# A change to a kernel

A Trainium2 kernel in raw Bass. Each change is traced through the code before it is run; then its result is given, and at the end why.

## The inputs

From the reference program:

~~~python
D_MODEL = 1024
BATCH = 1
SEQ = 256
DEPTH = 2
N_MIXERS = 2
SB_HEADS = 16
SB_HEAD_DIM = D_MODEL // SB_HEADS
SB_BLOCK = 128
RET_HEADS = 4
RET_QK_DIM = D_MODEL // RET_HEADS
RET_V_DIM = 2 * D_MODEL // RET_HEADS
RET_CHUNK = 128
ROPE_BASE = 10000.0
MLP_HIDDEN = 4 * D_MODEL
RMS_EPS = 1e-6
GN_EPS = 1e-6
N_SB_LAYERS = (DEPTH + N_MIXERS - 1) // N_MIXERS
N_RET_LAYERS = DEPTH // N_MIXERS
F32 = jnp.float32
N_A_LAYERS = DEPTH // 2
N_B_LAYERS = DEPTH - N_A_LAYERS
EPS = 1e-6
NEG_INF = -1e30
ROPE_THETA = 10000.0
GLA_HEADS = 4
GLA_DK = D_MODEL // (2 * GLA_HEADS)
GLA_DV = D_MODEL // GLA_HEADS
GLA_GATE_RANK = 16
GLA_TAU = 16.0
GLA_CHUNK = 64
GLA_IN = 2 * GLA_HEADS * GLA_DK + 2 * GLA_HEADS * GLA_DV + GLA_GATE_RANK
NSA_HEADS = 16
NSA_KV_HEADS = 4
NSA_GROUP = NSA_HEADS // NSA_KV_HEADS
NSA_HEAD_DIM = D_MODEL // NSA_HEADS
CMP_BLOCK = 32
CMP_STRIDE = 16
CMP_HIDDEN = 4 * NSA_HEAD_DIM
SEL_BLOCK = 64
SEL_TOPK = 16
WINDOW = 512
NSA_QCHUNK = 32
FFN_DIM = 2816
def setup_inputs(seed=0):
    out = dict(first_inputs(seed))
    for name, value in second_inputs(seed + 1).items():
        if name != "x":
            out[name + "_2"] = value
    return out
def setup_inputs(seed=0):
    import zlib
    import numpy as np
    out = dict(_drawn_inputs(seed))
    spreads = {}
    factors = {'norm_ffn_2': 3.129,
     'gla_norm_2': 4.837,
     'kv_norm_2': 8.0,
     'cmp_pe_k_2': 64.0,
     'cmp_pe_v_2': 64.0,
     'ffn_conv_b_2': 3.095,
     'norm_final_2': 8.678}
    for name, (base, spread) in spreads.items():
        noise = np.random.default_rng([zlib.crc32(name.encode()), seed]).standard_normal(out[name].shape)
        drawn = base * np.exp(spread * noise) if base else spread * noise
        out[name] = __import__('jax').numpy.asarray(drawn.astype(out[name].dtype))
    for name, factor in factors.items():
        out[name] = (out[name] * factor).astype(out[name].dtype)
    return out
~~~

## The kernel

This version passes the check below. Parts that the changes do not touch are left out, as marked.

~~~python
import numpy as np
import concourse.bass as bass
from concourse import mybir
F32 = mybir.dt.float32
F32R = mybir.dt.float32r
I32 = mybir.dt.int32
ALU = mybir.AluOpType
ACT = mybir.ActivationFunctionType
AX = mybir.AxisListType
T = 256
D = 1024
P = 128
TT = T // P
KT = D // P
# ... lines 15 to 53 left out
G_NSA = 161
G_END = 212
ARENA = 17408
def build(nc, ws, small, narrow, tables, decay, rows, x_in, out):
    from contextlib import ExitStack
    ctx = ExitStack()
    with ctx:
# ... lines 61 to 68 left out
        y_hi, y_lo = sb("y_hi", [P, KT, T], F32R), sb("y_lo", [P, KT, T], F32R)
# ... lines 70 to 77 left out
        ps = ctx.enter_context(nc.psum_tensor("ps", [P, 8, 512], F32))
# ... lines 79 to 94 left out
        rt_scale, scale = region(12288, T), region(17024, T)
# ... lines 96 to 130 left out
        ns_kd = region(0, 2, NSA_KV, T)
        ns_raw = region(2048, 2, NSA_KV, T)
        ns_s4 = [region(2048 + 768 * s, 2, 384) for s in range(3)] + [region(15104, 2, 384)]
        ns_slot = [0, 1, 2, 0, 1, 2, 0, 3, 1, 2, 0, 3, 1, 2, 0, 3]
        ns_s = [ns_s4[s] for s in ns_slot]
        ns_before = [max([j for j in range(it) if ns_slot[j] == ns_slot[it]], default=None) for it in range(16)]
        ns_kvs = region(4352, 2, 2, T)
        ns_x = region(5376, 2, 16, 60)
        ns_p = [region(4352 + 768 * s, 2, 384) for s in range(4)]
        ns_k, ns_t1 = region(7424, 2, 2, T), region(8448, 2, 2, T)
        ns_vbd = region(7424, 2, 8, 64)
        ns_cs, ns_cp = region(8448, TT, 16, CMP), region(8960, 4, P)
        ns_v = region(9472, TT, 512)
        ns_q, ns_qr = region(10496, KT, T), region(12544, KT, T)
        ns_t2 = [region(14592, 2, T), region(15616, 2, T)]
        ns_gt, ns_pre = region(15104, T), region(15104, 2, T)
        ns_h = region(15616, 4, 2, 64)
        ns_kc = region(16128, NSA_KV, 2 * CMP)
        ns_hv = region(16256, 2, 2, P)
        ns_gate = region(16768, TT, 48)
        ns_m, ns_l, ns_f = (region(16960 + 16 * j, 4, 2, 2) for j in range(3))
        ns_cm, ns_cl = region(16896, TT, 16), region(16928, TT, 16)
        ns_xhf, ns_xlf = (x[:, :, :].rearrange("p a t -> p (a t)") for x in (x_hi, x_lo))
# ... lines 154 to 159 stand in the diff
        tab_in, row_in = sem("tables_loaded"), sem("row_loaded")
        weights_in = [sem(f"weights_in{s}") for s in range(RAW)]
        hi_ready, lo_ready = sem("piece_hi"), sem("piece_lo")
        done = sem("piece_done")
        n_ready = sem("narrow_split")
        ss_ready, ms_ready, rstd_ready = sem("sumsq_ready"), sem("meansq_ready"), sem("rstd_ready")
        xs_ready, xt_done = [sem(f"xs_ready{c}") for c in range(2)], sem("norm_transposed")
        fold_ready, out_gained = sem("rstd_folded"), sem("output_gained")
        scale_done, scale_ready = sem("token_scale_spread"), sem("token_scale_ready")
        gains_ready, ones_ready = sem("gains_ready"), sem("ones_ready")
        xT_hi, xT_lo = sem("xT_hi"), sem("xT_lo")
        h_ready = sem("h_ready")
        pow_ready = sem("power_ready")
        act_step, dve_step = sem("act_step"), sem("dve_step")
        stored = sem("stored")
        def bank(u):
            return u if u < 2 else 4 + u % 4
# ... lines 177 to 182 stand in the diff
            def __init__(self, g0, chunks, dn, ahead, slots, closing):
                self.g0, self.chunks, self.dn, self.ahead, self.slots = g0, chunks, dn, ahead, slots
                self.closing = closing
            def up(self, c):
                return self.g0 + 2 * c + self.dn * max(c - self.ahead, 0)
            def down(self, c):
                return self.g0 + 2 * min(c + self.ahead + 1, self.chunks) + self.dn * c
            def tiles(self, c):
                n = 2 * self.dn
                return [n * (c % self.slots) + i for i in range(n)]
            def run(self, up, down):
                for c in range(self.chunks + self.ahead):
                    if c < self.chunks:
                        up(c)
                    if c >= self.ahead:
                        down(c - self.ahead)
        mlp_h = [Hidden(g, MLP_C, 2, 1, 2, 1) for g in G_MLP]
        ffn_h = [Hidden(g, FFN_C, 1, 3, 4, 2) for g in G_FFN]
        H_AT = [0, 4, 8, 12, 16, 18, 22, 26, 30, 34]
        XT_OF = {0: 0, 1: 1, 2: 2, 3: 3, 5: 4, 6: 5, 7: 6, "7b": 7, 8: 8}
        SCALE_OF = {0: 0, 2: 1, 5: 2, 6: 3, 7: 4, 8: 5}
        GAIN_OF = {0: 0, 1: 1, 2: 2, 3: 3, 5: 4, 6: 5, 7: 6, "7b": 7, 8: 8}
        sb_qk, ret_freed, gla_qk = sem("sb_qk"), sem("ret_freed"), sem("gla_qk")
        sb_v_in, ret_vg, gla_vr = sem("sb_values"), sem("ret_values_gates"), sem("gla_values_gates")
        gla_low_in, gla_alpha = sem("gla_low"), sem("gla_alpha")
        nsa_v_in, nsa_kv, nsa_raw_in = sem("nsa_values"), sem("nsa_kv_scaled"), sem("nsa_raw")
# ... lines 209 to 327 left out
        def _(pool):
# ... lines 329 to 405 left out
            for i in range(2):
                pool.wait_ge(nsa_kv, 3 + i)
                gp.tensor_tensor(ns_t1[:, i, :, :], ns_k[:, i, :, :], rcos, ALU.mult).then_inc(nsa_cos_product, 1)
            def ns_cos(u):
                pool.wait_ge(nsa_q_in, u + 1)
                v = slice(2 * u, 2 * u + 2)
                gp.tensor_tensor(ns_qr[:, v, :], ns_q[:, v, :], rcos, ALU.mult).then_inc(nsa_cos_product, 1)
            ns_cos(0)
            for it in range(16):
                pool.wait_ge(nsa_coef, it + 1)
                for t in range(2):
                    v = ns_s[it][:, :, P * t:P * t + P * (t + 1)]
                    f = ns_f[:, it % 4, :, t:t + 1].broadcast_to([P, 2, P * (t + 1)])
                    r = gp.tensor_tensor(v, v, f, ALU.mult)
                r.then_inc(nsa_p, 1)
                if it in (3, 4, 5):
                    ns_cos(it - 2)
            norm_power(8)
            norm_power(9)
        @block.tensor
        def _(pe):
            mm = nc.tensor.matmul
            def keep_clock(count, b=7):
                for _ in range(count):
                    mm(ps[:, b, :], ident, sm[:, 0:512], start=True, stop=True, skip_group_check=True)
            def turn_over(n, t, base=4, part=range(KT)):
# ... lines 432 to 438 stand in the diff
                    r = nc.tensor.transpose(ps[:, base + k // 2, t * T + (k % 2) * P:t * T + (k % 2 + 1) * P],
                                            h[:, t, k * P:(k + 1) * P], ident)
                    if k % 2 == 1:
                        r.then_inc(xt_done, 1)
            lower, upper = range(KT // 2), range(KT // 2, KT)
            def x_tiles(n, k, t=1):
                if k % 2 == 0:
                    pe.wait_ge(xT_lo, xt_at(n, t, k // 2))
            def spread(n, b=2):
                if n == 5:
                    pe.wait_ge(fold_ready, 1)
                else:
                    pe.wait_ge(rstd_ready, 2 * n + 2)
                for t in range(TT):
                    v = (rfold if n == 5 else rstd)[:, t:t + 1].broadcast_to([P, P])
                    r = nc.tensor.transpose(ps[:, b, t * P:(t + 1) * P], v, ident)
                r.then_inc(scale_done, 1)
            def split(g, e):
                pe.wait_ge(lo_ready, 2 * g + e + 1)
            def mm3(o, lh, ll, rh, rl, start, stop):
                mm(o, lh, rh, start=start, stop=False, skip_group_check=True)
                mm(o, lh, rl, start=False, stop=False, skip_group_check=True)
                return mm(o, ll, rh, start=False, stop=stop, skip_group_check=True)
            def transposed(g, b, first=None, mid=None, src=(x_hi, x_lo)):
                s = g % RING
                for j in range(2):
                    if j == 1 and mid is not None:
                        mid()
                    for k in range(KT):
                        if j == 0 and k % 4 == 0:
                            split(g, k // 4)
                        if first is not None and j == 0:
                            x_tiles(first, k)
                        c = k * 256 + j * P
                        r = mm3(ps[:, b, j * T:(j + 1) * T], w_hi[:, s, c:c + P], w_lo[:, s, c:c + P],
                                src[0][:, k, :], src[1][:, k, :], k == 0, k == KT - 1)
                r.then_inc(done, 1)
            def first_unit(g, b, n):
                s = g % RING
                for e in range(2):
                    for j in range(2):
# ... lines 480 to 487 left out
                        if (e, j) == (0, 0):
                            turn_over(n, 1, part=upper)
                r.then_inc(done, 1)
            def natural(g, banks, waits=(None, None), first=None, then=None):
                for e in range(2):
                    s = (g + e) % RING
                    for t in range(TT):
                        if e == 0 and waits[t] is not None:
                            pe.wait_ge(*waits[t])
                        for k in range(4):
# ... lines 498 to 505 left out
                            if first is not None and (e, t, k) == (0, 0, 2):
                                turn_over(first, 1, part=upper)
# ... lines 508 to 511 left out
            def add(g, tiles, t, k, first, last, src=(y_hi, y_lo)):
                for j in (2 * t, 2 * t + 1):
                    s, c = g % RING, k * D + (j % 2) * 512
                    r = mm3(ps[:, j, :], src[0][:, tiles[k], t * P:(t + 1) * P], src[1][:, tiles[k], t * P:(t + 1) * P],
                            w_hi[:, s, c:c + 512], w_lo[:, s, c:c + 512], first and k == 0, last and k == 1)
                return r
            def accumulate(g, tiles, first, mid=None, src=(y_hi, y_lo), order=(0, 1), wait=None):
                for k in range(2):
                    if k == 1 and mid is not None:
                        mid()
                    split(g, k)
                    for t in order:
                        if wait is not None and (k, t) == (0, 0):
                            pe.wait_ge(*wait)
                        r = add(g, tiles, t, k, first, False, src)
                r.then_inc(done, 1)
            def close(pieces, n, waits={}, src=(y_hi, y_lo)):
                for i, (g, tiles) in enumerate(pieces):
                    for k in range(2):
# ... lines 531 to 533 left out
                        r = add(g, tiles, 0, k, False, i == len(pieces) - 1, src)
                r.then_inc(quarter_done, 1)
                for c in range(2):
                    for i, (g, tiles) in enumerate(pieces):
                        end = i == len(pieces) - 1
                        for k in range(2):
                            at = k * D + c * 512
                            s = g % RING
                            r = mm3(ps[:, 2 + c, :], src[0][:, tiles[k], P:T], src[1][:, tiles[k], P:T],
# ... lines 543 to 549 left out
                            if len(pieces) == 1:
                                if c == 0 and k == 1:
                                    turn_over(n, 0)
                                if c == 1 and k == 0:
                                    turn_over(n, 1, part=lower)
                            elif i == 0 and k == 1:
                                if c == 0:
                                    turn_over(n, 0)
                                else:
                                    turn_over(n, 1, part=lower)
            def hidden(n, st, freed, ready, following, at=0):
                def up(c):
                    for u in (2 * c, 2 * c + 1):
# ... lines 563 to 566 left out
                        else:
                            transposed(st.up(c) + u % 2, bank(u),
                                       mid=(lambda: spread(n)) if u == 1 and n in SCALE_OF else None)
                def down(c):
# ... lines 571 to 575 left out
                    pieces = [(st.down(c_) + i, st.tiles(c_)[2 * i:2 * i + 2])
# ... lines 577 to 580 left out
                    else:
                        for i, (g, tiles) in enumerate(pieces):
                            accumulate(g, tiles, c == 0 and i == 0)
# ... lines 584 to 594 left out
            turn_over(0, 0, part=lower)
            for _ in range(12):
                mm(ps[:, 3, 0:P], ones[:, :], ones[:, :], start=True, stop=True, skip_group_check=True)
            def sb_first(g, banks):
# ... lines 599 to 608 left out
                turn_over(0, 1, part=lower)
                split(g, 1)
                quarter(0, 1)
                turn_over(0, 0, part=upper)
                quarter(1, 0)
                quarter(1, 1).then_inc(done, 1)
                turn_over(0, 1, part=upper)
# ... lines 616 to 653 left out
            transposed(G_SB + 3, 3, mid=lambda: spread(0, 4))
            pe.wait_ge(sb_v_in, 1)
            transposed(G_SB + 4, 0, mid=lambda: sb_z_(0))
# ... lines 657 to 659 left out
            transposed(G_SB + 6, 2, mid=lambda: sb_av(0))
            sb_next(1)
            transposed(G_SB + 7, 3, mid=lambda: sb_av(1))
# ... lines 663 to 669 left out
            transposed(G_SB + 10, 2, mid=lambda: sb_av(4))
            sb_next(5)
            pe.wait_ge(sb_out_copied, 5)
            transposed(G_SB + 11, 4, mid=lambda: sb_av(5))
            pe.wait_ge(sb_qk, 7)
            pe.wait_ge(sb_v_in, 4)
            accumulate(G_SB + 12, (0, 1), True, mid=lambda: sb_z_(6))
# ... lines 677 to 693 left out
            spread(2)
# ... lines 695 to 735 left out
            accumulate(G_RET + 25, (2, 3), False, mid=lambda: ret_turn(2))
            accumulate(G_RET + 26, (4, 5), False)
            accumulate(G_RET + 27, (6, 7), False, mid=lambda: ret_turn(3))
# ... lines 739 to 752 left out
            def gla_level_(p, l):
# ... lines 754 to 760 left out
                elif p == 0:
# ... lines 762 to 764 left out
                for i in range(2):
                    hd = 2 * p + i
                    for t in range(TT):
# ... lines 768 to 771 left out
                        elif l < 8:
# ... lines 773 to 775 left out
                        elif t == 0:
# ... lines 777 to 812 left out
                        x_hi[:, k, :], x_lo[:, k, :], k == 0, k == KT - 1)
            r.then_inc(gla_small_proj, 1)
            spread(5)
            transposed(G_GLA + 2, 5)
            transposed(G_GLA + 3, 6, mid=gla_logits)
            pe.wait_ge(gla_qk, 1)
            transposed(G_GLA + 4, 5)
            pe.wait_ge(gla_qk, 2)
            transposed(G_GLA + 5, 6, mid=lambda: gla_level_(0, 0))
            gla_level_(0, 1)
            natural(G_GLA + 6, (0, 1), ((gla_vr, 1), (gla_vr, 2)),
                    then={(0, 0): gla_both(2, 0), (0, 1): gla_both(3, 1), (1, 0): gla_both(4, 2), (1, 1): gla_both(5, 3)})
            natural(G_GLA + 8, (5, 6), ((gla_qk, 3), (gla_qk, 4)),
                    then={(0, 0): gla_both(6, 4), (0, 1): gla_both(7, 5), (1, 0): gla_both(8, 6),
                          (1, 1): lambda: gla_level_(1, 7)})
            natural(G_GLA + 10, (0, 1), ((gla_vr, 3), (gla_vr, 4)),
                    then={(0, 0): lambda: (gla_out(0), gla_level_(1, 8)), (0, 1): lambda: gla_out(1),
                          (1, 0): lambda: gla_turn(0)})
            pe.wait_ge(gla_yT_lo, 2)
            accumulate(G_GLA + 12, (0, 1), True, order=(1, 0), wait=(gla_vr, 8))
            accumulate(G_GLA + 13, (2, 3), False, mid=lambda: gla_turn(1))
            pe.wait_ge(gla_yT_lo, 4)
            close([(G_GLA + 14, (4, 5)), (G_GLA + 15, (6, 7))], 6)
# ... lines 836 to 848 stand in the diff
            def ns_swap(i):
                if i < 2:
                    pe.wait_ge(nsa_kv, 3 + i)
                else:
                    pe.wait_ge(nsa_q_in, i - 1)
                b, src = (4 + i, ns_k[:, i, :, :]) if i < 2 else (i % 2, ns_q[:, 2 * (i - 2):2 * (i - 2) + 2, :])
                mm(ps[:, b, :], swap, src, start=True, stop=True).then_inc(nsa_swapped, 1)
            def ns_first(i, e, mid=None):
                g = G_NSA + 7 + 2 * i + e
                s = g % RING
                pe.wait_ge(nsa_blocks, i + 1)
                for l in range(8):
                    if l == 4 and mid is not None:
                        mid()
                    if l % 4 == 0:
                        split(g, l // 4)
                    w, x = l * 256, (16 * i + 8 * e + l) * 60
                    r = mm3(ps[:, 2 + i, 0:256], ns_xhf[:, x:x + P], ns_xlf[:, x:x + P],
                            w_hi[:, s, w:w + 256], w_lo[:, s, w:w + 256], e + l == 0, e * l == 7)
                r.then_inc(done, 1)
            def ns_hidden_t():
                for i in range(2):
                    pe.wait_ge(nsa_inner_hidden, i + 1)
# ... lines 872 to 941 left out
                       start=True, stop=False, skip_group_check=True)
                for br in range(2):
                    v = ns_v[:, :, br * 256 + (pr // 2) * 64:br * 256 + (pr // 2) * 64 + 64]
                    for n, (t, s) in enumerate(((0, 0), (1, 0), (1, 1))):
                        for i in range(2):
                            r = mm(ps[64 * i:64 * i + 64, 6 + t, 384:512], v[:, s, :],
                                   ns_p[(2 * pr + br) % 4][:, i, n * P:(n + 1) * P], start=False,
                                   stop=br == 1 and s == t, skip_group_check=True)
                r.then_inc(nsa_o, 1)
            filled = [0]
            def ns_fill(halves=2):
                for _ in range(halves):
                    n = filled[0]
                    filled[0] += 1
                    i, k, t, j = n // 8, n // 4 % 2, n // 2 % 2, n % 4
                    if n == 0:
                        pe.wait_ge(nsa_sin, 6)
                    if n % 4 == 0:
                        pe.wait_ge(nsa_oT_lo, n // 4 + 1)
                        split(G_NSA + 14 + i, k)
                    g, c, v = G_NSA + 14 + i, k * D + (j % 2) * 512, slice(t * P, (t + 1) * P)
                    r = mm3(ps[:, j, :], x_hi[:, 2 * i + k, v], x_lo[:, 2 * i + k, v],
# ... lines 964 to 969 stand in the diff
                c = N_LOW + 48 * k
                r = mm3(ps[:, 1, 0:T], n_hi[:, c:c + P], n_lo[:, c:c + P], y_hi[:, k, :], y_lo[:, k, :],
                        k == 0, k == KT - 1)
            r.then_inc(nsa_small_proj, 1)
            ns_swap(2)
            ns_first(0, 0)
            pe.wait_ge(nsa_gates_transposed, 1)
            for t in range(TT):
                r = nc.tensor.transpose(ps[:, 1, T + t * 64:T + t * 64 + 48], ns_gt[0:48, t * P:(t + 1) * P],
                                        ident[0:48, 0:48])
            r.then_inc(nsa_gates_turned, 1)
            ns_qk(0)
            ns_first(0, 1)
            ns_qk(1)
            ns_first(1, 0)
            ns_t(0)
            ns_qk(2)
            ns_first(1, 1)
            ns_t(1)
            ns_qk(3)
            pe.wait_ge(nsa_gate_in, 1)
            transposed(G_NSA + 11, 1, src=mixed, mid=lambda: (ns_hidden_t(), ns_t(2)))
            ns_t(3)
            ns_swap(3)
            transposed(G_NSA + 12, 0, src=mixed, mid=lambda: (ns_cmp_kv(), ns_qk(4)))
# ... lines 995 to 998 left out
            transposed(G_NSA + 13, 1, src=mixed, mid=lambda: ns_cmp_t(0))
# ... lines 1000 to 1023 left out
        def _(act):
            A = nc.scalar.activation
            steps = [0]
            act.dma_start(sm[:, 0:S_CONV], small[:, 0:S_CONV]).then_inc(loaded, 16)
            def link(ins):
                steps[0] += 1
                ins.then_inc(act_step, 1)
                act.wait_ge(act_step, steps[0])
            def sumsq(n):
                for t in range(TT):
                    if n > 0:
                        act.wait_ge(h_ready, H_AT[n] - (2 if n != 5 else 1) * (1 - t))
                    A(xs[:, t, :], h[:, t, :], ACT.Square, accum_out=ssq[:, t:t + 1]).then_inc(ss_ready, 1)
            def hi_half(q):
                c = (q % 2) * HALF
                act.wait_ge(weights_in[q % RAW], 16 * (q // RAW + 1))
                A(w_hi[:, q // 2 % RING, c:c + HALF], ring[:, q % RAW, :], ACT.Copy).then_inc(hi_ready, 1)
            def hi(g):
                hi_half(2 * g)
                hi_half(2 * g + 1)
            def refill(g):
                if g + RING < G_END:
                    act.wait_ge(done, g + 1)
                    hi(g + RING)
            def gain(n, k):
                c = S_GAIN + GAIN_OF[n] * KT + k
# ... lines 1050 to 1056 stand in the diff
                    r.then_inc(xT_hi, 1)
            def norm(n, *late):
                tiles(n, 0)
                tiles(n, 1)
                for g in late[:-1]:
                    refill(g)
                sumsq(4 if n == 5 else n)
                refill(late[-1])
            def spread(n, dst):
                act.wait_ge(scale_done, SCALE_OF[n] + 1)
                A(dst, ps[:, 2, 0:T], ACT.Copy).then_inc(scale_ready, 1)
            def evac(b, g, dst, freed, func=ACT.Copy, scale=1.0):
                act.wait_ge(done, g + 1)
                A(dst, ps[:, b, :], func, scale=scale).then_inc(freed, 1)
            def mlp(n):
                freed, ready, hh, sq = mlp_s[n]
                st = mlp_h[n]
                def up(c):
                    if (n, c) == (0, 4):
                        act.wait_ge(narrow_in, 16)
                        act.wait_ge(rest_loaded, 16)
                        A(n_hi[:, :], narrow_raw, ACT.Copy).then_inc(n_ready, 1)
                    for u in (2 * c, 2 * c + 1):
# ... lines 1080 to 1085 left out
                        i = st.tiles(c)[2 * (u % 2)]
                        A(y_hi[:, i:i + 2, :], relu[:, u % 2, :].rearrange("p (a t) -> p a t", t=T), ACT.Square)\
# ... lines 1088 to 1094 left out
            def ffn(n):
# ... lines 1096 to 1102 left out
                def product_hi(u):
                    act.wait_ge(pr, at + u + 1)
                    A(y_hi[:, st.tiles(u // 2)[u % 2], :], prod[:, u % 2, :], ACT.Copy).then_inc(hh, 1)
                def up(c):
                    for u in (2 * c, 2 * c + 1):
                        act.wait_ge(freed, at + u + 1)
                        for e in range(2):
                            r = A(conv[:, u % 2, e, :], conv_in[:, u % 2, e, :], ACT.Identity,
                                  scale=par(u, 4 + e), bias=par(u, 6 + e))
# ... lines 1112 to 1126 left out
            tiles(0, 0, part=(0, 1))
            hi_half(0)
            hi_half(1)
            tiles(0, 1, part=(0, 1))
            tiles(0, 0, part=(2, 3))
            hi_half(2)
            tiles(0, 1, part=(2, 3))
# ... lines 1134 to 1143 left out
            for t in range(TT):
                evac(t, G_SB + 1, sb_v[:, t, 0:512], sb_v_in, scale=rstd[:, t:t + 1])
            act.wait_ge(scale_done, 1)
            A(scale, ps[:, 4, 0:T], ACT.Copy).then_inc(scale_ready, 1)
# ... lines 1148 to 1151 left out
            def sb_sigmoids(p):
                act.wait_ge(sb_z, p + 1)
                A(sb_keep[p % 2], pair_banks(p), ACT.Sigmoid, scale=-1.0).then_inc(sb_kept, 1)
# ... lines 1155 to 1158 left out
            def sb_hi(p):
                act.wait_ge(sb_out, p + 1)
                A(y_hi[:, p, :].rearrange("p (t q) -> p t q", q=P), ps[:, 4 + 2 * (p % 2):6 + 2 * (p % 2), 384:512],
# ... lines 1162 to 1165 left out
            for p in range(6):
# ... lines 1167 to 1171 left out
                if p == 3:
                    for t in range(TT):
                        evac(t, G_SB + 9, sb_v[:, t, 512:1024], sb_v_in, scale=rstd[:, t:t + 1])
# ... lines 1175 to 1191 left out
            spread(2, rt_scale)
            act.wait_ge(rstd_ready, 6)
            for t in range(TT):
                evac(t, G_RET + 1, rt_v[:, t, 0:512], ret_vg, scale=rstd[:, t:t + 1])
            for u in range(1, 10):
                refill(G_RET + u)
            def ret_scale(hd):
                act.wait_ge(ret_rstd, hd + 1)
                for t in range(TT):
                    v = rt_g[:, t, hd * 512:(hd + 1) * 512]
                    A(v, v, ACT.Copy, scale=rs8[:, 2 * hd + t:2 * hd + t + 1]).then_inc(ret_y, 1)
            def ret_turned(hd):
                for j in range(2):
# ... lines 1205 to 1209 left out
                    A(y_hi[:, i:i + 2, :], ps[:, rt_t[hd][j], :].rearrange("p (a t) -> p a t", t=T), ACT.Copy)\
                        .then_inc(ret_yT_hi, 1)
            for c in range(1, 8):
# ... lines 1213 to 1215 left out
                for t in range(TT):
                    evac(4 + (2 * c - 2 + t) % 4, G_RET + 9 + 2 * c,
                         (rt_v if c < 4 else rt_g)[:, t, (c % 4) * 512:(c % 4 + 1) * 512], ret_vg,
                         func=ACT.Copy if c < 4 else ACT.Silu, scale=rstd[:, t:t + 1])
# ... lines 1220 to 1239 left out
            for t in range(TT):
                evac(t, G_GLA + 1, gl_v[:, t, 0:512], gla_vr, scale=rfold[:, t:t + 1])
            refill(G_GLA + 1)
            spread(5, scale)
# ... lines 1244 to 1250 left out
            A(gl_x[:, :, :], gl_x[:, :, :], ACT.Exp, scale=-1.0 / 16.0).then_inc(gla_decay, 1)
# ... lines 1252 to 1265 left out
            def gla_turned(p):
                for g in (2 * p, 2 * p + 1):
                    act.wait_ge(gla_transposed, g + 1)
                    A(y_hi[:, 2 * g:2 * g + 2, :], ps[:, (2, 3, 5, 6)[g], :].rearrange("p (a t) -> p a t", t=T), ACT.Copy)\
# ... lines 1270 to 1273 left out
            for t in range(TT):
                evac(t, G_GLA + 7, gl_r[:, t, 0:512], gla_vr, func=ACT.Silu, scale=rfold[:, t:t + 1])
            refill(G_GLA + 7)
            refill(G_GLA + 8)
            gla_across_(0)
            for t in range(TT):
                evac(5 + t, G_GLA + 9, gl_v[:, t, 512:1024], gla_vr, scale=rfold[:, t:t + 1])
            refill(G_GLA + 9)
            gla_squares(0)
            gla_across_(1)
            gla_squares(1)
            refill(G_GLA + 10)
            gla_turned(0)
            for t in range(TT):
                evac(t, G_GLA + 11, gl_r[:, t, 512:1024], gla_vr, func=ACT.Silu, scale=rfold[:, t:t + 1])
            refill(G_GLA + 11)
            refill(G_GLA + 12)
            gla_turned(1)
            refill(G_GLA + 13)
            act.dma_start(tab[:, :], tables[3]).then_inc(tab_in, 16)
            act.dma_start(rowg[:, :], rows[2:3, :].partition_broadcast(P)).then_inc(row_in, 16)
            norm(6, G_GLA + 14, G_GLA + 15)
            spread(6, scale)
            ffn(0)
            norm(7, G_FFN[0] + 31, G_FFN[0] + 32)
            refill(G_NSA)
# ... lines 1300 to 1307 stand in the diff
                    src = ns_kvs[64 * o:64 * o + 64, u, :, :]
                    A(ns_raw[0:64, u, o:o + 3:2, :], src, ACT.Copy)
                    r = A(ns_raw[64:128, u, o:o + 3:2, 0:T - 1], src[:, :, 1:T], ACT.Copy)
                r.then_inc(nsa_raw_in, 1)
            def ns_inner_(i):
                act.wait_ge(done, G_NSA + 9 + 2 * i)
                A(ns_pre[0:60, i, :], ps[0:60, 2 + i, 0:256], ACT.Copy).then_inc(nsa_inner_hidden, 1)
            def ns_gelu_square():
                for i in range(2):
                    act.wait_ge(nsa_hidden, i + 1)
                    x = ps[:, 2 + i, 256:384].rearrange("p (c n) -> p c n", n=64)[:, :, 0:60]
                    A(ns_h[:, i, :, 0:60], x, ACT.Square).then_inc(nsa_square, 1)
            def ns_gelu_tanh():
                for i in range(2):
                    act.wait_ge(nsa_inner, i + 1)
                    A(ns_h[:, i, :, 0:60], ns_h[:, i, :, 0:60], ACT.Tanh, scale=0.7978845608028654).then_inc(nsa_tanh, 1)
            def ns_cmp_keys():
                act.wait_ge(nsa_cmp_kv, 2)
                for o in range(2):
                    r = A(ns_kc[64 * o:64 * o + 64, :, CMP * o:CMP * o + CMP],
                          ps[64 * o:64 * o + 64, 2, 384:448].rearrange("p (a n) -> p a n", n=CMP), ACT.Copy, scale=0.5)
                r.then_inc(nsa_kc, 1)
            def ns_cmp_exp(c):
# ... lines 1331 to 1336 left out
            def ns_exp(it):
                act.wait_ge(nsa_max, it + 1)
                for i in range(2):
                    for t in range(2):
                        v = ns_s[it][:, i, P * t:P * t + P * (t + 1)]
                        r = A(v, v, ACT.Exp, scale=-1.0, bias=ns_m[:, it % 4, i, t:t + 1],
                              accum_out=ns_l[:, it % 4, i, t:t + 1])
                r.then_inc(nsa_exp, 1)
            def ns_copy(it):
                act.wait_ge(nsa_pT, it + 1)
                if it >= 4:
                    act.wait_ge(nsa_o, it // 2 - 1)
                A(ns_p[it % 4][:, 0, :], ps[:, 6, 0:384], ACT.Copy).then_inc(nsa_pT_copied, 1)
            def ns_hi(pr):
                act.wait_ge(nsa_o, pr + 1)
                A(x_hi[:, pr, :].rearrange("p (t n) -> p t n", n=P), ns_o, ACT.Copy).then_inc(nsa_oT_hi, 1)
            def ns_kd_other(br):
                act.wait_ge(nsa_kd, br + 1)
                for o in range(2):
                    r = A(ns_kd[64 - 64 * o:128 - 64 * o, br, o:o + 3:2, :], ns_kd[64 * o:64 * o + 64, br, o:o + 3:2, :],
                          ACT.Copy)
                r.then_inc(nsa_kd_other, 1)
            refill(G_NSA + 2)
# ... lines 1360 to 1368 stand in the diff
                A(ns_xh[:, i, :, :], ns_x[:, i, :, :], ACT.Copy).then_inc(nsa_blocks_hi, 1)
            table = stat[:, 95:96]
            link(A(table, ones[:, 0:1], ACT.Sigmoid))
            refill(G_NSA + 6)
            ns_kd_other(0)
            act.wait_ge(nsa_gate_scaled, 1)
            A(ns_gt[0:48, :], ns_gt[0:48, :], ACT.Sigmoid).then_inc(nsa_gates_transposed, 1)
            ns_kd_other(1)
            link(A(table, ones[:, 0:1], ACT.Exp))
            act.wait_ge(nsa_gates_turned, 1)
            A(ns_gate[:, :, :], ps[:, 1, T:T + 128].rearrange("p (t n) -> p t n", n=64)[:, :, 0:48],
              ACT.Copy).then_inc(nsa_gate_in, 1)
            ns_exp(0)
            refill(G_NSA + 7)
            ns_exp(1)
            ns_copy(0)
            ns_inner_(0)
            refill(G_NSA + 8)
            ns_exp(2)
            ns_copy(1)
            ns_inner_(1)
            act.wait_ge(done, G_NSA + 10)
            hi_half(2 * (G_NSA + 13))
# ... lines 1392 to 1426 left out
            spread(8, scale)
# ... lines 1428 to 1432 left out
            def out_scale(t):
# ... lines 1434 to 1436 left out
                A(v, v, ACT.Copy, scale=rstd[:, t:t + 1]).then_inc(xs_ready[0], 1)
# ... lines 1438 to 1444 left out
        def _(dve):
# ... lines 1446 to 1468 left out
            def tiles(n, t, dst=(x_hi, x_lo), base=4, part=range(4)):
                for b in part:
                    dve.wait_ge(xT_hi, xt_at(n, t, b))
                    for k in (2 * b, 2 * b + 1):
                        v = slice(t * P, (t + 1) * P)
                        r = V.scalar_tensor_tensor(dst[1][:, k, v],
                                                   ps[:, base + b, t * T + (k % 2) * P:t * T + (k % 2 + 1) * P],
                                                   gain(n, k), dst[0][:, k, v].bitcast(F32), ALU.mult, ALU.subtract)
                    r.then_inc(xT_lo, 1)
# ... lines 1478 to 1494 left out
            def scaled(dst, src, sc, by=1.0):
                return V.scalar_tensor_tensor(dst, src.rearrange("p (a t) -> p a t", t=T), by,
                                              sc.unsqueeze(1).broadcast_to([P, 2, T]), ALU.mult, ALU.mult)
            def y_pair(i, b, ready):
                V.tensor_tensor(y_lo[:, i:i + 2, :], ps[:, b, :].rearrange("p (a t) -> p a t", t=T),
                                y_hi[:, i:i + 2, :].bitcast(F32), ALU.subtract).then_inc(ready, 1)
            def natural_norm(n, row, dst, ready):
                dve.wait_ge(row_in, 16 * (row + 1))
                dve.wait_ge(rstd_ready, 2 * n)
                for t in range(TT):
                    mean_square(n, t)
                    dve.wait_ge(rstd_ready, 2 * n + t + 1)
                    dve.wait_ge(xt_done, 8 * XT_OF[5] + 4 * (t + 1))
# ... lines 1508 to 1520 left out
            def residual(n, g, following, early=False, between=None):
# ... lines 1522 to 1526 left out
                tiles(following, 0)
# ... lines 1528 to 1531 left out
                tiles(following, 1, part=(0, 1))
                residual_part(n, g, 1, 1)
                tiles(following, 1, part=(2, 3))
            def mlp(n):
                freed, ready, hh, sq = mlp_s[n]
                st = mlp_h[n]
                def up(c):
# ... lines 1539 to 1542 left out
                    for u in (2 * c, 2 * c + 1):
# ... lines 1544 to 1548 left out
                        i = st.tiles(c)[2 * (u % 2)]
                        V.tensor_tensor(y_lo[:, i:i + 2, :], square[:, u % 2, :].rearrange("p (a t) -> p a t", t=T),
                                        y_hi[:, i:i + 2, :].bitcast(F32), ALU.subtract).then_inc(ready, 1)
# ... lines 1552 to 1557 left out
            def ffn(n):
# ... lines 1559 to 1573 left out
                def product_lo(u):
                    dve.wait_ge(pr, at + u + 1)
                    dve.wait_ge(hh, at + u + 1)
                    i = st.tiles(u // 2)[u % 2]
                    V.tensor_tensor(y_lo[:, i, :], prod[:, u % 2, :], y_hi[:, i, :].bitcast(F32), ALU.subtract)\
                     .then_inc(ready, 1)
                def up(c):
                    for u in (2 * c, 2 * c + 1):
                        g = st.up(c) + u % 2
                        dve.wait_ge(done, g + 1)
                        scaled(conv_in[:, u % 2, :, :], ps[:, bank(u), :], scale).then_inc(freed, 1)
# ... lines 1585 to 1620 left out
            tiles(0, 0, part=(0, 1))
            lo_half(0)
            lo_half(1)
            tiles(0, 1, part=(0, 1))
            tiles(0, 0, part=(2, 3))
            lo_half(2)
            tiles(0, 1, part=(2, 3))
# ... lines 1628 to 1631 left out
            def sb_unit(j):
# ... lines 1633 to 1635 left out
                scaled((sb_k if j % 2 else sb_q)[:, 2 * u:2 * u + 2, :], ps[:, b, :], scale, 1.0 if j % 2 else 0.125)\
# ... lines 1637 to 1650 left out
            def out_copy(p):
                dve.wait_ge(sb_out_hi, p + 1)
                V.tensor_tensor(y_lo[:, p, :].rearrange("p (t q) -> p t q", q=P),
                                ps[:, 4 + 2 * (p % 2):6 + 2 * (p % 2), 384:512],
                                y_hi[:, p, :].bitcast(F32).rearrange("p (t q) -> p t q", q=P),
# ... lines 1656 to 1753 left out
            V.tensor_tensor(gl_low, ps[0:16, 4, 0:T], scale[0:16, :], ALU.mult).then_inc(gla_low_in, 1)
            def gla_unit(u):
                dve.wait_ge(done, G_GLA + 2 + u + 1)
                scaled((gl_k if u % 2 else gl_q)[:, 2 * (u // 2):2 * (u // 2) + 2, :], ps[:, 5 + u % 2, :], scale,
# ... lines 1758 to 1834 left out
            gla_unit(3)
            gla_first(1)
            refill(G_GLA + 5)
            gla_step(0, 1)
            for l in range(2, 10):
                if l < 8:
                    gla_step(0, l)
                gla_step(1, l - 2)
                if l % 2 == 1:
                    refill(G_GLA + 6 + (l - 3) // 2)
            gla_meansq_(0)
            gla_y_(0)
            gla_meansq_(1)
            refill(G_GLA + 10)
            gla_turned(0)
            refill(G_GLA + 11)
            gla_y_(1)
            refill(G_GLA + 12)
            gla_turned(1)
            refill(G_GLA + 13)
            residual(6, G_GLA + 15, 6)
            norm(6, G_GLA + 14, G_GLA + 15)
            late = ffn(0)
# ... lines 1858 to 1869 stand in the diff
            rsin = tab[:, C_RSIN:C_RSIN + T].unsqueeze(1).broadcast_to([P, 2, T])
            def ns_sin(i):
                dve.wait_ge(nsa_swapped, i + 1)
                if i >= 2:
                    dve.wait_ge(nsa_roped, i - 2)
                V.tensor_tensor(ns_t2[i == 1], ps[:, 4 + i if i < 2 else i % 2, :].rearrange("p (a t) -> p a t", t=T), rsin,
                                ALU.mult).then_inc(nsa_sin, 1)
            def ns_roped(u):
                dve.wait_ge(nsa_sin, 3 + u)
                dve.wait_ge(nsa_cos_product, 3 + u)
                v = ns_qr[:, 2 * u:2 * u + 2, :]
                V.tensor_tensor(v, v, ns_t2[0], ALU.add).then_inc(nsa_roped, 1)
            def ns_rope(u):
                ns_sin(2 + u)
                ns_roped(u)
            def ns_gelu_inner():
                for i in range(2):
                    x = ps[:, 2 + i, 256:384].rearrange("p (c n) -> p c n", n=64)[:, :, 0:60]
                    a = ns_h[:, i, :, 0:60]
                    dve.wait_ge(nsa_square, i + 1)
                    link(V.tensor_scalar(a, a, 0.044715, 1.0, ALU.mult, ALU.add))
                    V.tensor_tensor(a, x, a, ALU.mult).then_inc(nsa_inner, 1)
            def ns_gelu():
# ... lines 1893 to 1949 left out
            def ns_coef(it):
                dve.wait_ge(nsa_exp, it + 1)
                if it >= 4:
                    dve.wait_ge(nsa_p, it - 3)
                l, f = ns_l[:, it % 4, :, :], ns_f[:, it % 4, :, :]
                link(V.reciprocal(f, l))
                pr, br = it // 2, it % 2
                if it == 0:
                    dve.wait_ge(nsa_gate_in, 1)
                g = ns_gate[:, :, 16 * (br + 1) + 2 * pr:16 * (br + 1) + 2 * pr + 2].rearrange("p t h -> p h t")
                V.tensor_tensor(f, f, g, ALU.mult).then_inc(nsa_coef, 1)
            def ns_lo(pr):
                dve.wait_ge(nsa_oT_hi, pr + 1)
                V.tensor_tensor(x_lo[:, pr, :].rearrange("p (t n) -> p t n", n=P), ns_o,
                                x_hi[:, pr, :].bitcast(F32).rearrange("p (t n) -> p t n", n=P), ALU.subtract)\
                 .then_inc(nsa_oT_lo, 1)
            def ns_copy(it):
                dve.wait_ge(nsa_pT, it + 1)
                if it >= 4:
                    dve.wait_ge(nsa_o, it // 2 - 1)
                V.tensor_copy(ns_p[it % 4][:, 1, :], ps[:, 7, 0:384]).then_inc(nsa_pT_copied2, 1)
            ns_unit(0)
# ... lines 1972 to 1981 stand in the diff
                dve.wait_ge(nsa_blocks_hi, i + 1)
                V.tensor_tensor(ns_xl[:, i, :, :], ns_x[:, i, :, :], ns_xh[:, i, :, :].bitcast(F32), ALU.subtract)\
                 .then_inc(nsa_blocks, 1)
            def ns_keys(br):
                dve.wait_ge(nsa_sin, br + 1)
                dve.wait_ge(nsa_cos_product, br + 1)
                for o in range(2):
                    v = slice(64 * o, 64 * o + 64)
                    r = V.tensor_tensor(ns_kd[v, br, o:o + 3:2, :], ns_t1[v, br, :, :], ns_t2[br][v, :, :], ALU.add)
                r.then_inc(nsa_kd, 1)
            ns_sin(0)
            ns_sin(1)
            ns_queries(0)
            ns_keys(0)
            dve.wait_ge(nsa_small_proj, 1)
            V.tensor_tensor(ns_gt[0:48, :], ps[0:48, 1, 0:T], scale[0:48, :], ALU.mult).then_inc(nsa_gate_scaled, 1)
            dve.wait_ge(nsa_kd, 1)
            ns_rope(0)
            ns_keys(1)
            refill(G_NSA + 6)
            ns_scores(0)
            V.memset(ns_kc[:, :, :], 0.0)
# ... lines 2004 to 2236 left out
~~~

## The check

Each version is built for the chip and then run in the instruction-level simulator with its race detector on. The run must end, and the outputs must be finite and agree with the reference within bounds. A version can fail by a data race, a semaphore race, a deadlock, NaN or inf, wrong values, a read of memory that it has not written, or a refusal by the build. The simulator fills memory that was never written with NaN and refuses most reads of bytes that still belong to an earlier tile. The race detector takes semaphore waits and drains, with what follows from them, as order. Queue order serves between TensorE's matmuls and transposes, except in the row-tile case below; on another engine it does not order a compute instruction's write after an earlier compute instruction's read, whatever the distance. It also counts as data races, when nothing orders them, two engines on one PSUM bank and 32-partition quadrant, reads included; two matmuls from different row tiles of one tiling mode into one bank and quadrant; and two Pool instructions in which different Q7 cores both read or both write the same 16 partitions, the cores being counted from each operand's start partition. A wait on an engine's compute instruction covers its earlier compute instructions. Most reads of SBUF or PSUM bytes last written under another tensor's name are refused, padding included.

## Change 1, to the kernel above

~~~diff
--- before.py
+++ after.py
@@ -154,6 +154,7 @@
         ns_xh, ns_xl = (x[:, 0:1920].rearrange("p (i l n) -> p i l n", i=2, n=60) for x in (ns_xhf, ns_xlf))
         ns_cmp_at = ps[:, 4:6, 384:512]
         ns_o = ps[:, 6:8, 384:512]
+        ns_bank = (3, 0, 4, 5)
         loaded, rest_loaded, narrow_in = sem("small_loaded"), sem("small_rest_loaded"), sem("narrow_loaded")
         x_loaded = [[sem(f"x_loaded{t}{c}") for c in range(2)] for t in range(TT)]
         quarter_done = sem("quarter_of_stage_done")
@@ -177,6 +178,8 @@
         def xt_at(n, t, b):
             at = ((1, 2, 5, 6), (3, 4, 7, 8))[t][b] if n == 0 else 4 * t + b + 1
             return 8 * XT_OF[n] + at
+        def turned_at(n, t, b):
+            return xt_at(n, t, b) - 8 * (n in ("7b", 8))
         def plus(n, turn, each):
             return n if turn is None else turn * each + n
         class Hidden:
@@ -432,7 +435,7 @@
                 for k in part:
                     if n == 0 and k % 4 == 0:
                         pe.wait_ge(x_loaded[t][k // 4], 16)
-                    elif n not in (0, "7b") and k % 4 == 0:
+                    elif n and k % 4 == 0:
                         pe.wait_ge(h_ready, H_AT[4 if n == 5 else n] - 3 + 2 * t + k // 4)
                     if t == 1 and k % 2 == 0:
                         pe.wait_ge(xT_lo, xt_at(n, 0, k // 2))
@@ -836,13 +839,14 @@
             hidden(6, ffn_h[0], ffn_s[0], ffn_s[1], 7)
             natural(G_NSA, (0, 1), first=7)
             spread(7)
-            transposed(G_NSA + 2, 4)
-            transposed(G_NSA + 3, 5)
+            transposed(G_NSA + 2, ns_bank[0])
+            pe.wait_ge(nsa_v_in, 1)
+            transposed(G_NSA + 3, ns_bank[1])
+            pe.wait_ge(xT_lo, xt_at("7b", 1, 3))
+            transposed(G_NSA + 4, ns_bank[2])
+            transposed(G_NSA + 5, ns_bank[3])
             pe.wait_ge(nsa_v_in, 2)
             pe.wait_ge(scale_ready, SCALE_OF[7] + 1)
-            turn_over("7b", 0, 0)
-            transposed(G_NSA + 4, 6)
-            transposed(G_NSA + 5, 7, mid=lambda: turn_over("7b", 1, 0))
             pe.wait_ge(tab_in, 80)
             swap = tab[:, C_SWAP:C_SWAP + P]
             mixed = (y_hi, y_lo)
@@ -964,6 +968,7 @@
                             w_hi[:, g % RING, c:c + 512], w_lo[:, g % RING, c:c + 512], i + k == 0, False)
                     if n % 8 == 7:
                         r.then_inc(done, 1)
+            pe.wait_ge(nsa_kv, 2)
             transposed(G_NSA + 6, 0, first="7b", src=mixed, mid=lambda: (ns_swap(0), ns_swap(1)))
             pe.wait_ge(n_ready, 2)
             for k in range(KT):
@@ -1050,7 +1055,9 @@
                 return sm[:, c:c + 1]
             def tiles(n, t, dst=x_hi, base=4, part=range(4)):
                 for b in part:
-                    act.wait_ge(xt_done, xt_at(n, t, b))
+                    act.wait_ge(xt_done, turned_at(n, t, b))
+                    if n == "7b":
+                        act.wait_ge(xT_lo, xt_at("7b", 0, b) if t else xt_at(7, 1, b))
                     for k in (2 * b, 2 * b + 1):
                         r = A(dst[:, k, t * P:(t + 1) * P], ps[:, base + b, t * T + (k % 2) * P:t * T + (k % 2 + 1) * P],
                               ACT.Copy, scale=gain(n, k))
@@ -1300,8 +1307,10 @@
             act.wait_ge(rstd_ready, 16)
             for t in range(TT):
                 evac(t, G_NSA + 1, ns_v[:, t, :], nsa_v_in, scale=rstd[:, t:t + 1])
+            tiles("7b", 0, y_hi)
+            spread(7, scale)
+            tiles("7b", 1, y_hi)
             refill(G_NSA + 1)
-            spread(7, scale)
             def ns_raw_(u):
                 act.wait_ge(nsa_kv, u + 1)
                 for o in range(2):
@@ -1360,9 +1369,7 @@
             ns_raw_(0)
             refill(G_NSA + 3)
             ns_raw_(1)
-            tiles("7b", 0, y_hi, 0)
             refill(G_NSA + 4)
-            tiles("7b", 1, y_hi, 0)
             refill(G_NSA + 5)
             for i in range(2):
                 act.wait_ge(nsa_blocks_f32, i + 1)
@@ -1858,12 +1865,14 @@
             residual(7, G_FFN[0] + 32, 7, between=late)
             norm(7, G_FFN[0] + 31, G_FFN[0] + 32)
             refill(G_NSA)
+            tiles("7b", 0, (y_hi, y_lo))
+            tiles("7b", 1, (y_hi, y_lo))
             refill(G_NSA + 1)
             dve.wait_ge(tab_in, 80)
             dve.wait_ge(scale_ready, SCALE_OF[7] + 1)
             def ns_unit(u):
                 dve.wait_ge(done, G_NSA + 2 + u + 1)
-                scaled(ns_kvs[:, u, :, :] if u < 2 else ns_k[:, u - 2, :, :], ps[:, 4 + u, :], scale).then_inc(nsa_kv, 1)
+                scaled(ns_kvs[:, u, :, :] if u < 2 else ns_k[:, u - 2, :, :], ps[:, ns_bank[u], :], scale).then_inc(nsa_kv, 1)
             def ns_queries(u):
                 dve.wait_ge(done, G_NSA + (7 if u == 0 else 11 + u))
                 scaled(ns_q[:, 2 * u:2 * u + 2, :], ps[:, u % 2, :], scale, 0.125).then_inc(nsa_q_in, 1)
@@ -1972,10 +1981,8 @@
             refill(G_NSA + 2)
             ns_unit(1)
             refill(G_NSA + 3)
-            tiles("7b", 0, (y_hi, y_lo), 0)
             ns_unit(2)
             refill(G_NSA + 4)
-            tiles("7b", 1, (y_hi, y_lo), 0)
             ns_unit(3)
             refill(G_NSA + 5)
             for i in range(2):
~~~

### Trace

1. Hunks in order.
 - `ns_bank = (3, 0, 4, 5)` names the PSUM banks of the four key and value units.
 - `turned_at` subtracts 8 from the `xt_done` target for "7b" and 8.
 - The `turn_over` guard becomes `elif n and ...`.
 - PE: both `turn_over("7b", ...)` calls go. Pieces G_NSA+2..5 move from banks 4, 5, 6, 7 to 3, 0, 4, 5. New waits are `nsa_v_in` 1 and `xT_lo` at ("7b",1,3), then `nsa_kv` 2 before G_NSA+6.
 - ScalarE `tiles` waits on `turned_at`, and for "7b" also on `xT_lo`.
 - ScalarE and VectorE run the "7b" tiles earlier, from base 4. `spread(7, scale)` moves between the two ScalarE halves.
 - `ns_unit` reads `ns_bank[u]`.

2. Does "7b" still get the right data? The old `turn_over("7b", t, 0)` transposed the same `h` as `turn_over(7, t)`, unscaled. `gain(n, k)` is applied in `tiles`, and `n` picks the gain column. The block `ps[:, base + b, t*T + (k%2)*P ...]` has the same layout at base 4, and h is not changed between. Banks 4 to 7 therefore hold the needed operand, provided that nothing overwrites them.

3. `xt_done` counts. The increments come four per `turn_over` pair of halves, eight per norm: norms 0, 1, 2, 3, 5, 6 make 48, and norm 7 ends at 56. For "7b", `xt_at` is 56+4t+b+1, less 8 gives 48+4t+b+1, the values of norm 7. For 8, `xt_at` is 64+..., less 8 gives 57..64, just what `turn_over(8)` produces now. The visible VectorE wait uses `8 * XT_OF[5]` = 32, ahead of the removal. Waits on `xt_done` in the parts left out cannot be seen.

4. `xT_hi` and `xT_lo` counts. Both "7b" tile passes still run on both engines, eight increments each, so these stay at 64 after "7b". `xt_at` is unchanged for them, and `turn_over(8, 1)` waiting `xt_at(8, 0, ..)` on `xT_lo` still agrees.

5. Guard: for n=0 with k%4≠0 the `elif n` is false, as `n not in (0, "7b")` was. For 1..8 both are true. "7b" no longer enters.

6. Two readers on one bank. ScalarE reads bank 4+b for ("7b",0,b) after `xT_lo` ≥ xt_at(7,1,b): VectorE's last norm 7 read of that bank is complete. VectorE reads ("7b",0,b) after `xT_hi` at ("7b",0,b), which is ScalarE's increment after its read. ScalarE returns to bank 4+b for t=1 after `xT_lo` ≥ xt_at("7b",0,b) = 57+b. VectorE follows on `xT_hi` 61+b. First trip b=0: bank 4 goes ScalarE 57, VectorE 57, ScalarE 61, VectorE 61. Last b=3: bank 7 goes the same way with 60, 60, 64, 64. While VectorE is in bank 4 ScalarE may be in bank 5, a different bank. No collision remains.

7. PE writes against those reads. Between norm 7's transposes and "7b", PE writes banks 0 and 1 (`natural`), 2 (`spread`), 3 and 0 (new). Banks 4 and 5 come after `xT_lo` ≥ 64, VectorE's last tile, which itself followed ScalarE's last. Banks 6 and 7 are written only after that wait as well.

8. Bank 3 for G_NSA+2: who read it last? `add` filled bank 3 with the FFN output and VectorE's `residual_part(n, g, 1, 1)` reads it. The upper half of `turn_over(7, 1)`, run inside `natural`, waits `h_ready` ≥ H_AT[7]-3+2+1 = H_AT[7], the full count, so that read is over. Bank 2's spread is in another bank.

9. Bank 0 for G_NSA+3: ScalarE's `evac(0, ...)` reads it and increments `nsa_v_in` to 1; PE waits 1. `evac(1)` may still read bank 1, harmless. Bank 1 is next written by the small projection, after the kept wait `nsa_v_in` 2.

10. Units out and next writers. `ns_unit(0)` reads bank 3, `ns_unit(1)` bank 0. G_NSA+6 writes bank 0 after `nsa_kv` 2, and `ns_first(1, ..)` writes bank 3 later still. `ns_unit(2)` reads bank 4; `ns_swap(0)` writes bank 4 after `nsa_kv` 3. `ns_unit(3)` reads bank 5; `ns_swap(1)` writes it after `nsa_kv` 4. Exactly matched. Bank 2 is rewritten by `ns_first(0, ..)`, behind the kept `scale_ready` wait.

11. Are y_hi and y_lo free that early? The last FFN matmuls read them. ScalarE's `evac` has waited `done` ≥ G_NSA+2, and VectorE's `refill(G_NSA)` follows, through `hi_ready`, ScalarE's, which waits G_NSA+1; both lie after the FFN pieces on the in-order PE. VectorE's `product_lo` reads of y_hi fed those matmuls, so they are covered too. Readers afterwards: G_NSA+6 waits `x_tiles("7b", k)`, whose last is 64.

12. Does the earlier `spread(7, scale)` overwrite a scale still in use? FFN's `scaled(conv_in...)` reads lead through `freed` to the products and matmuls, all before `done` G_NSA+2. VectorE's new readers wait `scale_ready` 5.

13. Deadlock? ScalarE: `evac` needs G_NSA and G_NSA+1, supplied by refills before this point for any ring of at least two slots. Then tiles t=0 needs only norm 7's finished counts, `spread` needs PE's spread, issued with no "7b" dependence, and tiles t=1 needs VectorE's t=0. VectorE t=0 needs only ScalarE's t=0. After that both reach `refill(G_NSA + 1)`. PE's block on `xT_lo` 64 comes after issuing G_NSA+3. Even if that piece needed `refill(G_NSA + 1)`, neither engine needs G_NSA+2 or +3 to finish the tiles. PE's `nsa_kv` 2 needs units 0 and 1, which wait `done` G_NSA+3 and +4. No cycle.

14. `has_written` state. The printed new users of banks 3, 0, 4 and 5 begin with start=True, as do the swaps and `ns_first`. The Trainium skill's PSUM page says such a matmul clears its bank and quadrants and overwrites. Banks 6 and 7 now last hold transposes instead of projections; their first NSA writes are left out, while the `ns_o` group's visible lead-in has start=True.

15. x buffers: G_NSA+5 is still the last reader of x from norm 7. Both engines keep `refill(G_NSA + 5)`, where ScalarE waits `done` G_NSA+6 and VectorE follows it through `hi_ready`, before `ns_xh` and `ns_xl` overwrite them.

16. Weighing: counts, bank handovers and buffer reuse all close. The riskiest new access is ScalarE's second visit to banks 4 to 7 beside VectorE, closed by `act.wait_ge(xT_lo, xt_at("7b", 0, b) if t else xt_at(7, 1, b))`. The residue is a possible unseen `xt_done` wait with the old count. A pass is forecast.

Verdict before the run: it passes the check (chance of passing: 88 in 100).

### Result

The version passed the check.

## Why change 1 passed

A near version failed with a data race:

~~~text
PsumBankConflict: PSUM bank conflict (core 0): DVE READ(ps) and the earlier Activation READ(ps) both use PSUM bank 4, partitions 0-31, and nothing orders them: the earlier instruction is Activation instruction #735 and engine DVE is only synchronized with Activation instructions through #726.
Prior Instruction I-11304 : ACT Activation out=[dt.float32r@y_hi_set+384:[[2048, 128], [1, 128]]] in=[dt.float32@ps_set+2432:[[4096, 128], [1, 128]], 0, dt.float32@sm_set+57:[[1492, 128], [1, 1]], 0] func=ActivationFunctionType.Copy  update:S[xT_hi]++1
[cut]
~~~

From that version to this one:

~~~diff
--- before.py
+++ after.py
@@ -969,4 +969,5 @@
                     if n % 8 == 7:
                         r.then_inc(done, 1)
+            pe.wait_ge(nsa_kv, 2)
             transposed(G_NSA + 6, 0, first="7b", src=mixed, mid=lambda: (ns_swap(0), ns_swap(1)))
             pe.wait_ge(n_ready, 2)
@@ -1056,4 +1057,6 @@
                 for b in part:
                     act.wait_ge(xt_done, turned_at(n, t, b))
+                    if n == "7b":
+                        act.wait_ge(xT_lo, xt_at("7b", 0, b) if t else xt_at(7, 1, b))
                     for k in (2 * b, 2 * b + 1):
                         r = A(dst[:, k, t * P:(t + 1) * P], ps[:, base + b, t * T + (k % 2) * P:t * T + (k % 2 + 1) * P],
~~~

The easiest place to break is the second visit to banks 4 to 7. The "7b" tiles now reread norm 7's transposes there, one half after the other, on ScalarE and VectorE, and no PE transpose of their own separates the visits.

`xt_done` no longer orders them: `turned_at` gives 49 to 56, all reached already. VectorE follows ScalarE through `xT_hi`, but nothing in the near version held ScalarE's second half back behind VectorE's first.

Its message shows this. The Activation writes `y_hi_set+384` (k=1, second token half) and reads `ps_set+2432`, which is bank 4 at column 384. That is `tiles("7b", 1, y_hi)`, b=0. VectorE is synchronized only through #726. Counting back from #735 over `spread` gives ScalarE's first-half k=1, so the reader is likely VectorE's `("7b", 0, 0)`.

The added `act.wait_ge(xT_lo, xt_at("7b", 0, b) if t else xt_at(7, 1, b))` asks for 57+b before the second half and 53+b before the first. Each is VectorE's increment after its previous read of that bank. The other added line, `pe.wait_ge(nsa_kv, 2)`, is not about this message: it orders G_NSA+6's write of bank 0 after the read by `ns_unit(1)`.

The deciding rule is in the message and the Trainium skill's PSUM page: two engines on one bank and quadrant collide, reads included. Before the change, the "7b" tiles did not read bank 4: "7b" had its own transposes at base 0, and bank 4 held the projection G_NSA+2.

The trace in hindsight. The forecast was right. Step 6 decided it: it walked bank 4 through 57, 57, 61, 61 and bank 7 through 60, 60, 64, 64, and named both halves of the new wait. Step 8 relied on the body of `residual_part`, which is left out. Step 7 took banks 6 and 7 as unwritten although possible callers of `keep_clock` are left out. Step 14 left their first attention writes open. The pass settles in the simulator the doubt about an unseen `xt_done` wait with the old count, and those left-out readers and writers; it settles nothing about the chip.

To carry over. When a second pass rereads PSUM banks in place of a fresh transpose, check that each of the two reading engines waits for the other's previous read of the same bank, since the producer's count no longer separates them.
